# A change to a kernel

A Trainium2 kernel in Tile for eight cores. Each change is traced through the code before it is run; then its result is given, and at the end why.

## The inputs

From the reference program:

~~~python
D_MODEL = 2048
BATCH = 1
SEQ = 512
DEPTH = 1
CHUNK = 64
Q_BLOCK = 128
FOX_HEADS = 8
FOX_HEAD_DIM = 128
GDN_HEADS = 8
GDN_HEAD_DIM = 128
GDN_CONV = 4
D_FF = 5632
FFN_CONV = 3
EPS = 1e-6
FOX_W = FOX_HEADS * FOX_HEAD_DIM
GDN_W = GDN_HEADS * GDN_HEAD_DIM
MIX_W = FOX_W + GDN_W
IN_SIZES = (3 * FOX_W, FOX_HEADS, 3 * GDN_W, GDN_HEADS, GDN_HEADS, GDN_W)
IN_COLS = 3 * FOX_W + FOX_HEADS + 4 * GDN_W + 2 * GDN_HEADS
kernel_name = "hybrid_fox_gdn_convffn_block"
_drawn_inputs = setup_float32
def setup_float32(seed: int = 0) -> dict:
    key = jax.random.key(0)
    ks = jax.random.split(key, 24)
    f32 = jnp.float32
    def nrm(k, shape, s):
        return s * jax.random.normal(k, shape, f32)
    def gain(k, n):
        return 1.0 + 0.05 * jax.random.normal(k, (DEPTH, n), f32)
    dt = jnp.exp(jax.random.uniform(ks[10], (DEPTH, GDN_HEADS), f32,
                                    minval=math.log(1e-3), maxval=math.log(1e-1)))
    return {
        "x": nrm(ks[0], (BATCH, SEQ, D_MODEL), 1.0),
        "c": nrm(ks[1], (BATCH, D_MODEL), 1.0),
        "w_ada": nrm(ks[2], (DEPTH, D_MODEL, 6 * D_MODEL), D_MODEL ** -0.5),
        "b_ada": nrm(ks[3], (DEPTH, 6 * D_MODEL), 0.02),
        "norm_mix_pre": gain(ks[4], D_MODEL),
        "norm_mix_post": gain(ks[5], D_MODEL),
        "w_in": nrm(ks[6], (DEPTH, D_MODEL, IN_COLS), D_MODEL ** -0.5),
        "fox_forget_bias": jax.random.uniform(ks[7], (DEPTH, FOX_HEADS), f32, minval=1.0, maxval=5.0),
        "fox_out_norm": gain(ks[8], FOX_HEAD_DIM),
        "gdn_conv_w": nrm(ks[9], (DEPTH, GDN_CONV, 3 * GDN_W), GDN_CONV ** -0.5),
        "gdn_A_log": jnp.log(jax.random.uniform(ks[11], (DEPTH, GDN_HEADS), f32, minval=1.0, maxval=16.0)),
        "gdn_dt_bias": dt + jnp.log(-jnp.expm1(-dt)),
        "gdn_out_norm": gain(ks[12], GDN_HEAD_DIM),
        "w_out": nrm(ks[13], (DEPTH, MIX_W, D_MODEL), MIX_W ** -0.5),
        "norm_ffn_pre": gain(ks[14], D_MODEL),
        "norm_ffn_post": gain(ks[15], D_MODEL),
        "w_up": nrm(ks[16], (DEPTH, D_MODEL, 2 * D_FF), D_MODEL ** -0.5),
        "ffn_conv_w": nrm(ks[17], (DEPTH, FFN_CONV, 2 * D_FF), FFN_CONV ** -0.5),
        "ffn_conv_b": nrm(ks[18], (DEPTH, 2 * D_FF), 0.02),
        "w_down": nrm(ks[19], (DEPTH, D_FF, D_MODEL), D_FF ** -0.5),
    }
def setup_float32(seed=0):
    import zlib
    import numpy as np
    out = dict(_drawn_inputs(seed))
    spreads = {}
    factors = {'gdn_out_norm': 3.521, 'ffn_conv_b': 5.917}
    for name, (base, spread) in spreads.items():
        noise = np.random.default_rng([zlib.crc32(name.encode()), seed]).standard_normal(out[name].shape)
        drawn = base * np.exp(spread * noise) if base else spread * noise
        out[name] = __import__('jax').numpy.asarray(drawn.astype(out[name].dtype))
    for name, factor in factors.items():
        out[name] = (out[name] * factor).astype(out[name].dtype)
    return out
def setup_inputs():
    return {k: jnp.asarray(v).astype(jnp.bfloat16) for k, v in setup_float32(0).items()}
~~~

## The kernel

This version passes the check below. Parts that the changes do not touch are left out, as marked.

~~~python
import concourse.tile as tile
import concourse.bass as bass
from concourse import mybir
from concourse.kernels.custom_comms.mesh import tile_mesh_einops_device
BF = mybir.dt.bfloat16
F32 = mybir.dt.float32
ALU = mybir.AluOpType
ACT = mybir.ActivationFunctionType
AX = mybir.AxisListType
G8 = [list(range(8))]
EPS = 1e-6
NEG = -30000.0
TH = 256
HOP = 200.0
class Model:
    def __init__(self, start):
        self.free = {k: start for k in ("PE", "ACT", "DVE", "POOL")}
        self.wr, self.rd = {}, {}
        self.step_end = start
    def put(self, kind, cost, out, ins, wait=True):
# ... lines 21 to 30 left out
        end = t + cost
        self.free[kind] = end
# ... lines 33 to 37 left out
        if wait:
# ... lines 39 to 41 left out
class Engine:
    def __init__(self, eng, kind, model, wait=True):
        self.__dict__.update(eng=eng, kind=kind, model=model, wait=wait)
    def cost(self, op, out, ins, kw):
        n = out.free_size()
        psum = any("PSUM" in str(x.space) for x in ins)
        if self.kind == "PE":
            f32 = any(x.dtype == F32 for x in ins)
            return 26.0 + n * (2.1 if f32 else 0.5)
        if self.kind == "ACT":
            return 95.0 + 0.83 * n + (150.0 if hasattr(kw.get("scale"), "shape") else 0.0)
        if self.kind == "POOL":
            return 345.0 + 160.0 * n if kw.get("op") == ALU.pow else 133.0 + 2.1 * n
        small = all(x.dtype == BF for x in ins) and out.dtype == BF and not psum
        if op.startswith("tensor_scalar") or op in ("tensor_copy", "memset"):
            return 70.0 + n * (1.04 if psum else 0.26 if small else 0.52)
        if op == "scalar_tensor_tensor":
            return 130.0 + 1.04 * n
        if "reduce" in op:
            return 70.0 + 1.04 * max(x.free_size() for x in ins)
        return 70.0 + n * (0.52 if small else 1.04)
    def __getattr__(self, op):
        f = getattr(self.eng, op)
        def call(*a, **kw):
            out = kw["out"] if "out" in kw else a[0]
            aps = [x for x in list(a) + list(kw.values()) if hasattr(x, "free_size") and x is not out]
            outs = [out] + ([kw["accum_out"]] if kw.get("accum_out") is not None else [])
            aps = [x for x in aps if not any(x is o for o in outs)]
            def names(xs):
                return [x.name for x in xs if not x.name.rsplit("_", 1)[0] in REGIONS]
            self.model.put(self.kind, self.cost(op, out, aps, kw), names(outs), names(aps), self.wait)
            return f(*a, **kw)
        return call
def input_shard_spec():
    return {}
def kernel(tc, ins, outs):
# ... lines 78 to 83 stand in the diff
    out2 = outs[0][0] if len(outs[0].shape) == 3 else outs[0]
    x2 = ins["x"][0]
    with tc.sbuf_pool(name="w", bufs=1) as pw, tc.sbuf_pool(name="t", bufs=1) as pt, tc.psum_pool(name="pb", bufs=2) as pb, tc.psum_pool(
        name="pm", bufs=6
    ) as pm, tc.manual_schedule(engines={ENG.PE, ENG.Activation, ENG.DVE, ENG.Pool, ENG.SP}):
        def big(shape=(128, 2, 256), dt=F32):
            return pb.tile(list(shape), dt, tag="big", name="big")
        def mx(shape, dt=F32):
            return pm.tile(list(shape), dt, tag="mx", name="mx")
        def mf(shape, dt=F32):
            return pm.tile(list(shape), dt, tag="mx", name="mx")
        def wt(shape, dt, name, tag=None):
            return pw.tile(list(shape), dt, name=name, tag=tag or name)
# ... lines 97 to 100 left out
        SHARED.update({"sq": "b512", "o2": "b512", "bdiag": "b512", "zjk": "b512", "fA1": "b512", "onf": "b512", "ong": "b512", "fin": "b512", "zr": "b512"})
        SHARED.update({"CT": "k8", "qd": "f1k", "ysq3": "k8", "thg": "cth", "ogf": "ogg", "hm": "ysq", "e0": "b512", "bdt2": "f1k", "bdt4": "f1k", "bdt16": "f1k", "bdt32": "f1k"})
        BUFS = {"f1k": 4, "b512": 6, "ub": 3, "k8": 3, "kq": 2, "vsl": 2, "sqq": 2, "gD": 2, "gE": 2, "gDB": 2, "XZ": 7, "Y": 4, "Z0": 2, "dgl": 2, "kr": 2, "aT": 2, "RW": 2, "kt": 2, "UW": 2, "AT": 2, "QH": 2, "LT": 2, "ogg": 2, "thg": 2, "cth": 2, "fp": 1, "fpT": 1, "ysq": 2, "dg": 2, "ysq3": 1, "fs": 1}
        def tt(shape, dt, tag, bufs=None):
            tg = SHARED.get(tag, tag)
            n = BUFS.get(tg, 2 if shape[-1] < 64 else 1)
            return pt.tile(list(shape), dt, name=tag, tag=tg, bufs=n)
        def ag(out, in_, pattern, ns, stream=None, gather=None, **kw):
            model.put("POOL", 500.0, [out.name], [in_.name])
            e = model.wr[out.name]
            model.wr[out.name] = (e[0] + ns, "DMA")
            model.step_end = max(model.step_end, e[0] + ns)
            tile_mesh_einops_device(tc, out, in_, replica_groups=G8, stream=stream, **{gather or "repeat": pattern}, **kw)
        def spread(ps, col, rhs, **kw):
            T.matmul(ps, lhsT=col.to_broadcast([128, 128]), rhs=rhs, **kw)
        def pow_rsq(out, in_, scale, eps=EPS):
            V.tensor_scalar(out=out, in0=in_, scalar1=scale, scalar2=eps, op0=ALU.mult, op1=ALU.add)
            P.tensor_tensor(out=out, in0=out, in1=mhalf[:, 0 : out.shape[-1]], op=ALU.pow)
        xs = wt([128, 4, 2048], BF, "xs")
# ... lines 120 to 122 left out
        slot = {1: 0, 0: 1, 2: 2, 4: 3, 3: 4}
        paced = []
        def load(out, in_, after=None, window=3):
            i = nc.sync.dma_start(out=out, in_=in_)
            if after is None and len(paced) >= window:
                after = paced[-window]
            if after is not None:
                tc.add_manual_dep(i.ins, after.ins.name, mybir.DependencyInfo(mybir.DependencyClass.Sync, mybir.DependencyReason.DATA), reason="pace")
            paced.append(i)
        def load_ada(i, window=3):
# ... lines 133 to 144 left out
        wv = wt([128, 16, 131], BF, "wv")
        def load_wi(j, col, window=3, after=None):
# ... lines 147 to 195 left out
        ident = wt([128, 128], BF, "ident")
# ... lines 197 to 200 left out
        def rows(q, dst0, n, src):
            q.dma_start(out=vr[dst0 : dst0 + n, :], in_=src)
# ... lines 203 to 215 left out
        bds = {1: identf}
# ... lines 217 to 226 left out
        S.activation(e0[:], cT[:], ACT.Tanh, scale=0.5)
        V.scalar_tensor_tensor(out=cS[:], in0=e0[:], scalar=1.0, in1=cT[:], op0=ALU.add, op1=ALU.mult)
        pc = mx([128, 16], BF)
        T.transpose(pc[:, :], cS[:], ident[:16, :16])
        V.tensor_scalar_mul(condz[:, :, 0:1], pc[:].unsqueeze(2), 0.5)
        hT = wt([128, 2, 16, 256], BF, "hT")
        ssq = {}
        def x_square(b):
            ssq[b] = tt([128, 1], F32, "xss")
            jk = hT[:, 1, 8 * b : 8 * b + 8, :].rearrange("p a b -> p (a b)")
            if b % 2 == 0:
                S.activation(jk, xs[:, b, :], ACT.Square, accum_out=ssq[b][:])
            else:
                V.scalar_tensor_tensor(out=jk, in0=xs[:, b, :], scalar=1.0, in1=xs[:, b, :], op0=ALU.mult, op1=ALU.mult, accum_out=ssq[b][:])
        def x_scale(b):
# ... lines 242 to 265 stand in the diff
                    T.matmul(
# ... lines 267 to 272 stand in the diff
        ada_cols(pcol, 2, ada_w[1], True, False)
        pv = mx([128, 46], BF)
        T.transpose(pv[:], vr[:46, :], ident[:46, :46])
# ... lines 276 to 279 left out
        bd8 = bds[8]
        lm = wt([128, 6, 128], BF, "lm")
        for i, s_ in enumerate((1, 2, 4, 8, 16, 32)):
# ... lines 283 to 290 stand in the diff
                V.tensor_scalar_mul(dwt[:, w, j, :], ident[:], vc[:, 34 + 3 * w + j : 35 + 3 * w + j])
        modl = wt([128, 4], F32, "modl")
        modl_done = V.tensor_add(modl[:], pcol[:], vc[:, 16:20])
        modg = wt([128, 8, 4], F32, "modg")
        ag(modg[:], modl[:], "R p f -> S p R f", 900.0)
        more_loads(modl_done)
        triF = wt([128, 256], F32, "triF")
        P.memset(triF[:], 1.0)
        sel(triF[:, 0:128], onesf[:], [[1, 128]], 0, -1, 0.0)
        triU = wt([128, 128], F32, "triU")
        P.tensor_mul(triU[:], triF[:, 0:128], bds[64][:])
        mup = wt([128, 128], F32, "mup")
        P.tensor_scalar(out=mup[:], in0=triU[:], scalar1=-NEG, scalar2=NEG, op0=ALU.mult, op1=ALU.add)
# ... lines 304 to 320 stand in the diff
            V.reduce_sum(m[:], identf[:].rearrange("p (f j) -> p j f", j=16), AX.X)
            V.tensor_copy(row8[:].rearrange("p (f j) -> p f j", j=16), m[:].unsqueeze(1).to_broadcast([128, 8, 16]))
        fc = wt([128, 6, 8], F32, "fc")
        fx = wt([128, 4], F32, "fx")
        def ffn_cols():
            pf = mx([128, 7, 8], BF)
            for i in range(5):
                T.transpose(pf[:, i, :], vr2[:, 128 * i : 128 * i + 128], ident[:8, :8])
            T.transpose(pf[:64, 5, :], vr2[:, 640:704], ident[:8, :8])
            T.transpose(pf[:, 6, :], vr2[:, 576:704], ident[:8, :8])
# ... lines 331 to 342 left out
        def ada_rows(w):
            ps = mx([128, 256])
# ... lines 345 to 351 left out
        done = {("h", 0): 18700.0, ("w", 1): 18300.0, ("w", "fab"): 18300.0, ("x", 2): 21000.0, ("x", 3): 22500.0, ("w", 0): 25500.0, ("w", 2): 28400.0, ("w", "v"): 31300.0}
        done.update({("w", 4): 34200.0, ("w", 5): 37100.0, ("w", 3): 40000.0, ("ada", 2): 43500.0, ("ada", 4): 50500.0, ("ada", 3): 53500.0})
        model.free.update(PE=18600.0, ACT=21000.0, DVE=21000.0, POOL=20000.0)
        model.step_end = 0.0
        def mark(ev, lat=0.0):
            done[ev] = max(model.step_end, model.free["PE"]) + HOP + lat
        def run(streams):
            live = [[0.0, g, None] for g in streams]
            while live:
                best, soon = None, None
                now = model.free["PE"]
                for s in live:
                    if s[2] is not None:
                        if s[2] not in done:
                            continue
                        s[0] = max(s[0], done[s[2]])
                        s[2] = None
                    if s[0] <= now + 50.0:
                        best = s
                        break
                    if soon is None or s[0] < soon[0]:
                        soon = s
                if best is None:
                    assert soon is not None, [s[2] for s in live]
                    best = soon
                    model.free["PE"] = max(now, soon[0])
# ... lines 378 to 387 stand in the diff
                    best[0] = max(model.free["PE"], model.step_end + HOP)
                else:
                    best[0] = model.free["PE"]
# ... lines 391 to 398 left out
        og = wt([128, 2, 8, 2, 256], BF, "og", tag="xs")
        def mm_fm(ps, h, j):
            for k in range(16):
                T.matmul(ps[:], lhsT=wi[:, j, k, :], rhs=hT[:, h, k, :], start=(k == 0), stop=(k == 15))
                if k % 2:
                    yield 270, 0
        def proj_j(h, j):
            yield "need", "w", j
            ps = big([128, 256])
# ... lines 408 to 410 left out
        def proj_fab(h):
            yield "need", "w", "fab"
            ps = mx([128, 2, 4])
# ... lines 414 to 421 left out
        def proj_tok(b):
            yield "need", "w", "v"
            ps = big([128, 128])
# ... lines 425 to 430 left out
        def proj_f(h, j):
            sl = slice(TH * h, TH * h + TH)
            yield "need", "w", j
            ps = big([128, 256])
# ... lines 435 to 447 left out
        be = wt([128, 4], F32, "be")
        hbe = wt([128, 4], F32, "hbe")
        def gates(h):
            yield "need", "fab", h
            c = slice(2 * h, 2 * h + 2)
            zz = tt([128, 2, 2], F32, "zz")
            V.tensor_scalar(out=zz[:, :, 0], in0=fab[:, c, 0], scalar1=hs[:, 0:1], scalar2=-1.0, op0=ALU.add, op1=ALU.mult)
            V.tensor_scalar(out=zz[:, :, 1], in0=fab[:, c, 1], scalar1=hs[:, 2:3], scalar2=None, op0=ALU.add)
            ab = tt([128, 2, 2], F32, "zab")
            V.scalar_tensor_tensor(out=ab[:], in0=zz[:], scalar=-1.0, in1=zz[:], op0=ALU.mult, op1=ALU.max)
            S.activation(ab[:], ab[:], ACT.Exp, scale=-1.0)
            tb = tt([128, 2], F32, "tbe")
            S.activation(tb[:], fab[:, c, 2], ACT.Tanh, scale=0.5)
            V.tensor_scalar(out=be[:, c], in0=tb[:], scalar1=0.5, scalar2=0.5, op0=ALU.mult, op1=ALU.add)
            V.tensor_scalar_mul(hbe[:, c], be[:, c], 0.5)
            S.activation(ab[:], ab[:], ACT.Ln, bias=1.0)
            sp = tt([128, 2, 2], F32, "sp")
            V.scalar_tensor_tensor(out=sp[:], in0=zz[:], scalar=0.0, in1=ab[:], op0=ALU.max, op1=ALU.add)
            V.tensor_scalar_mul(gcol[:, c], sp[:, :, 1], negA[:])
            V.tensor_scalar_mul(lf[:, c], sp[:, :, 0], -1.0)
            mark(("gates", h), 2600)
            yield 0, 0
        def bc(col, n=128):
            return col.unsqueeze(2).to_broadcast([128, col.shape[1], n])
        def mb(m):
            return m.unsqueeze(1).to_broadcast([128, 2, 128])
        dk = {}
        def decay(h):
            yield "need", "gates", h
            g = gcol[:, 2 * h : 2 * h + 2]
            bh = be[:, 2 * h : 2 * h + 2]
# ... lines 479 to 506 stand in the diff
            V.tensor_mul(bk[:], bh, rk[:])
            yield 0, 1
            pbt = mx([128, 2, 128])
            for b in range(2):
                spread(pbt[:, b], bk[:, b : b + 1], ident[:], start=True, stop=True)
            DB = tt([128, 2, 128], F32, "gDB")
# ... lines 513 to 523 stand in the diff
        def pre(h):
            kq = tt([128, 2, 2, 128], BF, "kq")
            vs = tt([128, 256], BF, "vsl")
            sqq = tt([128, 256], BF, "sqq")
            rk = tt([128, 2], F32, "rk")
            cv[h] = (kq, vs, sqq, rk)
            for j in (1, 0, 2):
# ... lines 531 to 533 left out
                acc = mx([128, 256])
# ... lines 535 to 537 left out
                S.activation(th[:], acc[:], ACT.Tanh, scale=0.5)
                yield 530, 0
                if j == 2:
                    V.scalar_tensor_tensor(out=vs[:], in0=th[:], scalar=1.0, in1=acc[:], op0=ALU.add, op1=ALU.mult)
# ... lines 542 to 555 left out
                ps = mx([128, 2])
# ... lines 557 to 562 left out
        def rows(h):
            yield "need", "kq", h, 1
            kq, vs, sqq, rk = cv[h]
            pk = mx([128, 2, 128], BF)
            for b in range(2):
                T.transpose(pk[:, b, :], kq[:, b, 0, :], ident[:])
            kr = tt([128, 2, 128], BF, "kr")
            VX.tensor_copy(kr[:], pk[:])
            yield "need", "dk", h
            D, E, DB, dgl, beg, tl2 = dk[h]
            pkk = mx([128, 2, 128])
# ... lines 574 to 576 left out
            for b in range(2):
                V.scalar_tensor_tensor(out=LT[:, b], in0=pkk[:, b], scalar=rk[:, b : b + 1], in1=DB[:, b], op0=ALU.mult, op1=ALU.mult)
# ... lines 579 to 581 left out
            V.tensor_sub(Z0[:], mb(ident[:]), CT[:, 0])
            V.tensor_mul(CT[:, 1], LT[:], mb(lm[:, 1, :]))
# ... lines 584 to 596 stand in the diff
                T.transpose(pv[:, b, :], vs[:, 128 * b : 128 * b + 128], ident[:])
            V.tensor_mul(RW[:, :, 0:128], pv[:], bc(hbe[:, 2 * h : 2 * h + 2]))
            gd["RW", h] = RW
            mark(("RW", h))
            yield "need", "kq", h, 0
            pkq = mx([128, 2, 128])
            for b in range(2):
                T.matmul(pkq[:, b], lhsT=kq[:, b, 0, :], rhs=kq[:, b, 1, :], start=True, stop=True)
# ... lines 605 to 610 stand in the diff
            mark(("aT", h))
            yield 0, 0
        def inverse(h, b):
            yield "need", "lt", h
            CT, Z0 = gd[h, "L"]
            def out(o, i, scale=1.0):
                if b:
                    S.mul(o, i, scale)
                elif scale == 1.0:
                    V.tensor_copy(o, i)
                else:
                    V.tensor_scalar_mul(o, i, scale)
            Z = Z0[:, b, :]
            px = mx([128, 128], BF)
            T.transpose(px[:], Z, ident[:])
            XZ = tt([128, 2, 128], BF, "XZ")
            out(XZ[:, 0], px[:])
# ... lines 628 to 650 left out
            RW, UW = gd_rw(h)
# ... lines 652 to 656 left out
            RW, kt, aT, qd = gd[h]
            dgl = dk[h][3]
# ... lines 659 to 674 left out
        def gdn(h):
# ... lines 676 to 679 left out
            RW, kt, aT, qd = gd[h]
# ... lines 681 to 704 left out
            S.activation(o2[:], po[:], ACT.Square)
            if h == 0:
                step(3)
                mark(("S", h))
            og_ = tt([128, 256], F32, "ogg")
            VX.scalar_tensor_tensor(out=og_[:], in0=po[:], scalar=hgain[:], in1=gsn[:, sl], op0=ALU.mult, op1=ALU.mult)
            yield 300, 1
            pr = mx([128, 2])
# ... lines 713 to 718 left out
            p2 = mx([128, 256])
            for b in range(2):
                spread(p2[:, 128 * b : 128 * b + 128], rc[:, b : b + 1], identf[:], start=True, stop=True)
            on = tt([128, 256], BF, "ong")
            V.tensor_mul(on[:], og_[:], p2[:])
            ag(og[:, h, :, 1, :], on[:], "R p f -> S p R f", 2500.0, stream="g")
            mark(("og", h, 1))
            yield 500, 0
        def fox_cum(h):
            sl = slice(TH * h, TH * h + TH)
            pc_ = mf([128, 256])
            spread(pc_[:], lf[:, 2 * h : 2 * h + 1], triF[:], start=True, stop=False)
            spread(pc_[:, 128:256], lf[:, 2 * h + 1 : 2 * h + 2], triF[:, 0:128], start=False, stop=True)
            if h == 0:
                V.tensor_copy(cumb[:, sl], pc_[:])
            else:
                V.tensor_scalar(out=cumb[:, sl], in0=pc_[:], scalar1=cumb[:, TH * h - 1 : TH * h], scalar2=None, op0=ALU.add)
# ... lines 736 to 741 stand in the diff
            yield from fox_cum(h)
            mark(("cum", h))
# ... lines 744 to 748 left out
            for qq in range(2):
                qi = 2 * h + qq
                n = 128 * (qi + 1)
                ps = mf([128, 512])
                T.matmul(ps[:, 0:n], lhsT=qT[:, 128 * qi : 128 * qi + 128], rhs=kT[:, 0:n], start=True, stop=False)
                T.matmul(ps[:, n - 128 : n], lhsT=ident[:], rhs=mqk[:], start=False, stop=True)
                s = tt([128, 512], F32, "fs")
                V.scalar_tensor_tensor(out=s[:, 0:n], in0=ps[:, 0:n], scalar=128.0**-0.5, in1=cumb[:, 0:n], op0=ALU.mult, op1=ALU.subtract)
# ... lines 757 to 772 left out
            S.activation(o2[:], po[:], ACT.Square)
            V.scalar_tensor_tensor(out=ls[:], in0=ls[:], scalar=EPS, in1=ls[:], op0=ALU.mult, op1=ALU.mult)
# ... lines 775 to 780 left out
            P.tensor_tensor(out=rc[:], in0=rc[:], in1=mhalf[:, 0:2], op=ALU.pow)
# ... lines 782 to 784 left out
            p2 = mf([128, 256])
            for b in range(2):
                spread(p2[:, 128 * b : 128 * b + 128], rc[:, b : b + 1], identf[:], start=True, stop=True)
            on = tt([128, 256], BF, "onf")
            V.tensor_mul(on[:], og_[:], p2[:])
            ag(og[:, h, :, 0, :], on[:], "R p f -> S p R f", 2500.0, stream="f")
            mark(("og", h, 0))
            yield 500, 0
        xoT = wt([128, 2, 512], BF, "xoT")
        mcol = wt([128, 6], F32, "mcol")
        W = {}
        x2c = wt([128, 4], F32, "x2c")
        def mods():
            yield "need", "ada", 2
            for f in range(2):
                px = mx([128, 512], BF)
                for b in range(4):
                    T.transpose(px[:, 128 * b : 128 * b + 128], xo[:, b, 128 * f : 128 * f + 128], ident[:])
                V.tensor_copy(xoT[:, f, :], px[:])
                yield 270, 500
            p2 = mx([128, 4])
            for f in range(2):
                xq = tt([128, 512], BF, "ysq")
                S.activation(xq[:], xoT[:, f, :], ACT.Square)
                yield 0, 1
                for b in range(4):
                    T.matmul(p2[:, b : b + 1], lhsT=xq[:, 128 * b : 128 * b + 128], rhs=ones[:, 0:1], start=(f == 0 and b == 0), stop=(f == 1 and b == 3))
                yield 200, 0
            V.tensor_copy(x2c[:], p2[:])
            pcl = tt([128, 6], F32, "pclm")
            for j, i in enumerate((2, 4, 3)):
                yield "need", "ada", i
                pq = mx([128, 2])
                ada_cols(pq, 0, ada_w[i], True, True)
                V.tensor_copy(pcl[:, 2 * j : 2 * j + 2], pq[:])
                yield 200, 0
            V.tensor_add(mcol[:, 0:2], pcl[:, 0:2], vc[:, 20:22])
            V.tensor_mul(mcol[:, 0:2], mcol[:, 0:2], vc[:, 28:30])
            V.tensor_add(mcol[:, 2:4], pcl[:, 2:4], vc[:, 24:26])
            V.scalar_tensor_tensor(out=mcol[:, 2:4], in0=mcol[:, 2:4], scalar=1.0, in1=vc[:, 30:32], op0=ALU.add, op1=ALU.mult)
            V.tensor_add(mcol[:, 4:6], pcl[:, 4:6], vc[:, 22:24])
            mark(("mods",))
            load_up()
            ffn_cols()
            row_sums()
            yield 500, 0
        def gate_f():
# ... lines 832 to 841 left out
            g1 = wt([16, 256], F32, "gfrow")
# ... lines 843 to 847 left out
        def stage_d(h):
# ... lines 849 to 885 left out
            ag(s8[:], s1[:].rearrange("p q b -> p (q b)"), "R p f -> S p R f", 900.0)
            yield 300, 2800
            st = tt([128, 4, 2], F32, "s2")
            V.tensor_reduce(out=st[:].rearrange("p q b -> p (q b)"), in_=s8[:].rearrange("p r b -> p b r"), axis=AX.X, op=ALU.add)
# ... lines 890 to 892 left out
            pr1 = mx([128, 256])
            for b in range(2):
                spread(pr1[:, 128 * b : 128 * b + 128], r1[:, b : b + 1], identf[:], start=True, stop=True)
            u = tt([128, 2], F32, "r2u")
            V.tensor_mul(u[:], st[:, 2], r1[:])
            V.scalar_tensor_tensor(out=u[:], in0=st[:, 1], scalar=2.0, in1=u[:], op0=ALU.mult, op1=ALU.add)
            V.tensor_mul(u[:], u[:], r1[:])
            V.tensor_add(u[:], u[:], st[:, 3])
# ... lines 901 to 930 stand in the diff
                px = mx([128, 4, 128])
                for b in range(4):
                    T.transpose(px[:, b, :], x1T[:, f, 128 * b : 128 * b + 128], identf[:])
                    if b % 2:
                        yield 500, 0
                V.tensor_copy(xr[:, :, 128 * f : 128 * f + 128], px[:])
            yield 0, 600
            for b in range(4):
                ag(x1r[:, b, :], xr[:, b, :], "R (S p) n -> S (R p) n", 1300.0, stream=("x", b), gather="rearrange")
            W["x1r"] = x1r
            mark(("x1r",))
        def load_up():
            wu = wt([128, 16, 2, 640], BF, "wu", tag="wu")
            wux = wt([128, 16, 2, 64], BF, "wux", tag="wv")
            wuv = ins["w_up"][0].rearrange("(k p) (g c) -> p k g c", p=128, g=2)
            for c0, n, s in ((0, 256, 8), (256, 384, 4)):
                for g in range(2):
                    for kk in range(0, 16, s):
                        load(wu[:, kk : kk + s, g, c0 : c0 + n], wuv[:, kk : kk + s, g, bass.ds(pid * 704 + c0, n)], window=2)
            for g in range(2):
                load(wux[:, :, g, :], wuv[:, :, g, bass.ds(pid * 704 + 640, 64)], window=2)
            W.update(wu=wu, wux=wux)
        def load_down():
            yield "need", "h2", 0
            yield "need", "proj", 1
            wd = wt([128, 6, 2048], BF, "wd", tag="wi")
            for k in range(6):
                n = 128 if k < 5 else 64
                load(wd[:n, k, :], ins["w_down"][0, bass.ds(pid * 704 + 128 * k, n), :], window=2)
            W["wd"] = wd
            yield 0, 0
        act = wt([128, 6, 512], BF, "act")
        def conv3(j, ub):
# ... lines 964 to 968 left out
            V.tensor_scalar(out=a[:], in0=ub[:, 2 : 2 + TH], scalar1=w[2], scalar2=w[3], op0=ALU.mult, op1=ALU.add)
            for i in (1, 0):
                V.scalar_tensor_tensor(out=a[:], in0=ub[:, i : i + TH], scalar=w[i], in1=a[:], op0=ALU.mult, op1=ALU.add)
            return a
        def up(h):
            sl = slice(TH * h, TH * h + TH)
            yield "need", "h2", h
            for i in range(6):
# ... lines 977 to 989 stand in the diff
                    S.copy(ub[:, 2 : 2 + TH], ps[:])
                    if h == 0:
                        V.tensor_copy(ut[:, j, :], ub[:, TH : TH + 2])
                    accs.append(conv3(j, ub))
                n = 64 if i == 5 else 128
                th = tt([128, 256], F32, "gsl")
                S.activation(th[:n], accs[0][:n], ACT.Tanh, scale=0.5)
                if i == 5:
                    vs = tt([64, 256], F32, "vsh")
                    S.copy(vs[:], accs[0][64:128, :])
                    val = vs[:]
                else:
# ... lines 1002 to 1027 stand in the diff
            yield "need", "zr", b
            yield "need", "x1r"
            zr = zr_[b]
            jk = tt([128, 256], BF, "zjk")
            ss = tt([128, 1], F32, "zss")
            S.activation(jk[:], zr[:], ACT.Square, accum_out=ss[:])
            pr = mx([128, 1])
            T.matmul(pr[:], lhsT=row8[:], rhs=ss[:], start=True, stop=True)
            rr = tt([128, 1], F32, "zrr")
            pow_rsq(rr[:], pr[:], 1.0 / 2048)
# ... lines 1038 to 1048 stand in the diff
            jk = [tt([128, 2048], BF, "k8") for _ in range(2)]
# ... lines 1050 to 1077 stand in the diff
            yield from proj_j(h, 1)
            yield from proj_fab(h)
            yield from proj_j(h, 0)
            yield from proj_j(h, 2)
            for b in (2 * h, 2 * h + 1):
                yield from proj_tok(b)
        def proj_x(h):
            yield "need", "h", h
            for j in (4, 5, 3):
                yield from proj_f(h, j)
# ... lines 1088 to 1096 stand in the diff
~~~

## The check

Each version is built for the chip and then run in the instruction-level simulator with its race detector on. The run must end, and the outputs must be finite and agree with the reference within bounds. A version can fail by a data race, a semaphore race, a deadlock, NaN or inf, wrong values, a read of memory that it has not written, or a refusal by the build. The simulator fills memory that was never written with NaN and refuses most reads of bytes that still belong to an earlier tile. Tile gives a tile its slot at its first write; tiles of one tag take their slots in the order in which the code first writes them, while other ready work may be reordered; a deadlock over slots is found when the kernel is built. The race detector takes semaphore waits and drains, with what follows from them, as order. Queue order serves between TensorE's matmuls and transposes, except in the row-tile case below; on another engine it does not order a compute instruction's write after an earlier compute instruction's read, whatever the distance. It also counts as data races, when nothing orders them, two engines on one PSUM bank and 32-partition quadrant, reads included; two matmuls from different row tiles of one tiling mode into one bank and quadrant; and two Pool instructions in which different Q7 cores both read or both write the same 16 partitions, the cores being counted from each operand's start partition. A wait on an engine's compute instruction covers its earlier compute instructions. Most reads of SBUF or PSUM bytes last written under another tensor's name are refused, padding included.

## Change 1, to the kernel above

~~~diff
--- before.py
+++ after.py
@@ -78,6 +78,7 @@
     nc = tc.nc
     model = Model(0.0)
     V, S, P, T = Engine(nc.vector, "DVE", model), Engine(nc.scalar, "ACT", model), Engine(nc.gpsimd, "POOL", model), Engine(nc.tensor, "PE", model)
+    PX = Engine(nc.gpsimd, "POOL", model, wait=False)
     VX, SX = Engine(nc.vector, "DVE", model, wait=False), Engine(nc.scalar, "ACT", model, wait=False)
     ENG = mybir.EngineType
     pid = nc.sync.partition_id()
@@ -242,24 +243,16 @@
             rr = tt([128, 1], F32, "xrr")
             pow_rsq(rr[:], ssq[b][:], 1.0 / 2048)
             V.tensor_scalar_mul(xs[:, b, :], xs[:, b, :], rr[:])
-        def x_transpose(h, k4):
-            px = (mx if k4 % 2 else big)([128, 4, 256], BF)
-            for kk in range(4):
-                x_transpose_one(h, k4, kk, px)
-            return px
         def x_transpose_one(h, k4, kk, px):
             for b in range(2):
-                T.transpose(px[:, kk, 128 * b : 128 * b + 128], xs[:, 2 * h + b, 128 * (4 * k4 + kk) : 128 * (4 * k4 + kk) + 128], ident[:])
-        def x_out(h, k4, px):
-            for kk in range(4):
-                x_out_one(h, k4, kk, px)
-        def x_out_one(h, k4, kk, px):
+                T.transpose(px[:, 128 * b : 128 * b + 128], xs[:, 2 * h + b, 128 * (4 * k4 + kk) : 128 * (4 * k4 + kk) + 128], ident[:])
+        def x_out_one(h, k4, kk, px, eng):
             k = 4 * k4 + kk
             d = hT[:, h, k, :]
-            if k4 % 2:
-                S.activation(d, px[:, kk, :], ACT.Identity, scale=gsc[:, k : k + 1], bias=modg[:, k // 2, k % 2 : k % 2 + 1])
+            if eng is S:
+                S.activation(d, px, ACT.Identity, scale=gsc[:, k : k + 1], bias=modg[:, k // 2, k % 2 : k % 2 + 1])
             else:
-                V.tensor_scalar(out=d, in0=px[:, kk, :], scalar1=gsc[:, k : k + 1], scalar2=modg[:, k // 2, k % 2 : k % 2 + 1], op0=ALU.mult, op1=ALU.add)
+                eng.tensor_scalar(out=d, in0=px, scalar1=gsc[:, k : k + 1], scalar2=modg[:, k // 2, k % 2 : k % 2 + 1], op0=ALU.mult, op1=ALU.add)
         def ada_cols(ps, j0, w, first, last):
             for k in range(16):
                 for f in range(2):
@@ -267,6 +260,10 @@
                         ps[:, j0 + f : j0 + f + 1], lhsT=w[:, k, 128 * f : 128 * f + 128], rhs=condz[:, k, 0:1],
                         start=(first and k == 0 and f == 0), stop=(last and k == 15 and f == 1),
                     )
+        def warm(n):
+            pw_ = mx([128, 512])
+            for _ in range(n):
+                T.matmul(pw_[:], lhsT=ident[:], rhs=xs[:, 0, 0:512], start=True, stop=True)
         x_square(0)
         x_square(1)
         pcol = mx([128, 4])
@@ -283,8 +280,16 @@
             P.tensor_sub(lm[:, i, :], bds[2 * s_][:], bds[s_][:])
         vc = wt([128, 46], F32, "vc")
         V.tensor_copy(vc[:], pv[:])
-        px0 = [x_transpose(0, k4) for k4 in range(4)]
+        cuts = [(0, 4, V), (4, 4, S), (8, 4, V), (12, 3, S), (15, 1, V)]
+        px0 = []
+        for i, (k0, n, _) in enumerate(cuts):
+            px = (mx if i % 2 or i == 4 else big)([128, 4, 256], BF)
+            for kk in range(n):
+                x_transpose_one(0, 0, k0 + kk, px[:, kk])
+            px0.append(px)
+        warm(4)
         ada_cols(pcol, 0, ada_w[0], False, True)
+        warm(8)
         dwt = early[:, 1024:2560].rearrange("p (w j d) -> p w j d", w=4, j=3)
         for j in (1, 0, 2):
             for w in range(4):
@@ -304,17 +309,14 @@
         mqk = wt([128, 128], BF, "mqk")
         P.memset(mqk[:], 0.0)
         sel(mqk[:], mqk[:], [[-1, 128]], 0, 1, NEG)
-        ind = wt([128, 2], F32, "ind")
-        P.memset(ind[:], 0.0)
-        P.memset(ind[0:64, 0:1], 1.0)
-        P.memset(ind[64:128, 1:2], 1.0)
         gsc = wt([128, 16], F32, "gsc")
         V.scalar_tensor_tensor(
             out=gsc[:].rearrange("p (r f) -> p r f", f=2), in0=modg[:, :, 2:4], scalar=1.0,
             in1=vc[:, 0:16].rearrange("p (r f) -> p r f", f=2), op0=ALU.add, op1=ALU.mult,
         )
-        for k4 in range(4):
-            x_out(0, k4, px0[k4])
+        for (k0, n, eng), px in zip(cuts, px0):
+            for kk in range(n):
+                x_out_one(0, 0, k0 + kk, px[:, kk], eng)
         row8 = wt([128, 128], F32, "row8", tag="bd8")
         def row_sums():
             m = tt([128, 16], F32, "r16")
@@ -378,10 +380,13 @@
                 model.step_end = 0.0
                 with nc.named_scope(best[1].__name__):
                     r = next(best[1], None)
+                print("STEP %-10s pe %.2f->%.2f dve %.2f act %.2f pool %.2f end %.2f"%(best[1].__name__, now/1e3+8.3, model.free["PE"]/1e3+8.3, model.free["DVE"]/1e3+8.3, model.free["ACT"]/1e3+8.3, model.free["POOL"]/1e3+8.3, model.step_end/1e3+8.3), r)
                 if r is None:
                     live.remove(best)
                     continue
-                if r[0] == "need":
+                if r[0] == "on":
+                    best[0] = max(model.free["PE"], model.free[r[1]])
+                elif r[0] == "need":
                     best[2] = r[1:]
                     best[0] = max(best[0], model.free["PE"])
                 elif r[1]:
@@ -479,28 +484,18 @@
             pg = mx([128, 2, 128])
             for b in range(2):
                 spread(pg[:, b], g[:, b : b + 1], triU[:], start=True, stop=True)
-            pcl = mx([128, 8])
-            T.matmul(pcl[:, 0:2], lhsT=triU[:], rhs=g, start=True, stop=True)
-            T.matmul(pcl[:, 2:4], lhsT=bds[64][:], rhs=g, start=True, stop=True)
-            for b in range(2):
-                spread(pcl[:, 4 + 2 * b : 6 + 2 * b], g[:, b : b + 1], ind[:], start=True, stop=True)
+            pcl = mx([128, 2])
+            T.matmul(pcl[:], lhsT=triU[:], rhs=g, start=True, stop=True)
             D = tt([128, 2, 128], F32, "gD")
+            ncl = tt([128, 2], F32, "ncl")
+            V.tensor_scalar_mul(ncl[:], pcl[:], -1.0)
             V.tensor_add(D[:], pg[:], mb(mup[:]))
-            ncl = tt([128, 2], F32, "ncl")
-            V.tensor_scalar_mul(ncl[:], pcl[:, 0:2], -1.0)
-            cl = tt([128, 8], F32, "cl")
-            V.tensor_copy(cl[:], pcl[:])
             for b in range(2):
                 S.activation(D[:, b], D[:, b], ACT.Exp, bias=ncl[:, b : b + 1])
-            tl = tt([128, 2], F32, "tl")
-            VX.tensor_sub(tl[:], cl[:, 2:4], cl[:, 0:2])
             E = x1T[:, 1, TH * h : TH * h + TH].rearrange("p (b t) -> p b t", b=2)
             SX.activation(E, pg[:], ACT.Exp)
-            SX.activation(tl[:], tl[:], ACT.Exp)
-            egl = tt([128, 4], F32, "egl")
-            SX.activation(egl[:], cl[:, 4:8], ACT.Exp)
             beg = tt([128, 2], F32, "beg")
-            SX.activation(beg[:], cl[:, 0:2], ACT.Exp)
+            SX.activation(beg[:], ncl[:], ACT.Exp, scale=-1.0)
             yield "need", "kn", h
             rk = cv[h][3]
             bk = tt([128, 2], BF, "bk")
@@ -513,11 +508,11 @@
             V.tensor_mul(DB[:], pbt[:], D[:])
             mark(("dk", h))
             VX.scalar_tensor_tensor(out=beg[:], in0=beg[:], scalar=-1.0, in1=bk[:], op0=ALU.mult, op1=ALU.mult)
-            VX.tensor_mul(tl[:], tl[:], rk[:])
             tl2 = tt([128, 2, 2], F32, "tl2")
-            VX.tensor_mul(tl2[:], bc(tl[:], 2), ind[:].unsqueeze(1).to_broadcast([128, 2, 2]))
+            VX.tensor_mul(tl2[:], D[:].rearrange("p b (c t) -> p b c t", c=2)[:, :, :, 63], bc(rk[:], 2))
+            egl = E.rearrange("p b (c t) -> p (b c) t", c=2)[:, :, 63]
             dgl = tt([128, 4, 128], BF, "dgl")
-            VX.tensor_mul(dgl[:], ident[:].unsqueeze(1).to_broadcast([128, 4, 128]), bc(egl[:]))
+            PX.tensor_mul(dgl[:], ident[:].unsqueeze(1).to_broadcast([128, 4, 128]), bc(egl))
             dk[h] = (D, E, DB, dgl, beg, tl2)
             yield 130, 0
         cv = {}
@@ -584,13 +579,14 @@
             gd[h, "L"] = (CT, Z0)
             mark(("lt", h))
             for i in range(2, 6):
+                yield "on", "DVE"
                 VX.tensor_mul(CT[:, i], LT[:], mb(lm[:, i, :]))
-            yield 0, 1
+            yield "on", "DVE"
             RW = tt([128, 2, 256], BF, "RW")
             VX.tensor_mul(RW[:, :, 128:256], kr[:], bc(beg[:]))
             kt = tt([128, 2, 2, 128], BF, "kt")
             for b in range(2):
-                VX.tensor_mul(kt[:, b], kr[:, b].unsqueeze(1).to_broadcast([128, 2, 128]), bc(tl2[:, b, :]))
+                PX.tensor_mul(kt[:, b], kr[:, b].unsqueeze(1).to_broadcast([128, 2, 128]), bc(tl2[:, b, :]))
             yield "need", "vs", h
             pv = mx([128, 2, 128], BF)
             for b in range(2):
@@ -605,6 +601,7 @@
             aT = tt([128, 2, 128], BF, "aT")
             for b in range(2):
                 V.scalar_tensor_tensor(out=aT[:, b], in0=pkq[:, b], scalar=rk[:, b : b + 1], in1=D[:, b], op0=ALU.mult, op1=ALU.mult)
+            yield "on", "DVE"
             qd = x1T[:, 0, TH * h : TH * h + TH].rearrange("p (b t) -> p b t", b=2)
             VX.tensor_mul(qd, kq[:, :, 1, :], E)
             gd[h] = (RW, kt, aT, qd)
@@ -736,6 +733,7 @@
             yield 900, 0
         def fox(h):
             yield "need", "gates", h
+            yield "need", "lt", h
             if h:
                 yield "need", "og", 0, 0
                 yield "need", "og", 0, 1
@@ -901,30 +899,30 @@
             V.tensor_scalar_max(u[:], u[:], 0.0)
             r2 = tt([128, 2], F32, "r2")
             pow_rsq(r2[:], u[:], 1.0 / 2048)
-            yield 0, 1
             V.tensor_mul(ym[:], ym[:], pr1[:].unsqueeze(1).to_broadcast([128, 2, 256]))
             V.tensor_add(x1T[:, :, sl], ym[:], xoT[:, :, sl])
             mark(("x1", h))
-            yield 500, 1
+            yield 0, 1
+            yield "need", "proj", h
             pr2 = mx([128, 256])
             for b in range(2):
                 spread(pr2[:, 128 * b : 128 * b + 128], r2[:, b : b + 1], identf[:], start=True, stop=True)
             hm = tt([128, 2, 256], BF, "hm")
+            hv = hT[:, h].rearrange("p (r f) t -> p r f t", f=2)
             for f in range(2):
                 t = tt([128, 256], F32, "hmt")
                 V.scalar_tensor_tensor(out=t[:], in0=x1T[:, f, sl], scalar=mcol[:, 2 + f : 3 + f], in1=pr2[:], op0=ALU.mult, op1=ALU.mult)
                 S.activation(hm[:, f, :], t[:], ACT.Identity, bias=mcol[:, 4 + f : 5 + f])
+                ag(hv[:, :, f], hm[:, f], "R p t -> S p R t", 2700.0, stream=("h", f))
+            mark(("h2", h), -1500.0)
             yield 500, 0
-            yield "need", "proj", h
-            ag(hT[:, h].rearrange("p (r f) t -> p r f t", f=2), hm[:], "R p f t -> S p R f t", 4200.0, stream="h")
-            mark(("h2", h))
         def x1_rows():
             yield "need", "x1", 1
             yield "need", "g1"
             yield "need", "h2", 1
             gafb = wt([128, 256], F32, "gafb")
             W["gafb"] = gafb
-            ag(gafb[:], W["g1"][:], "R p f -> S (R p) f", 1300.0, stream="h")
+            ag(gafb[:], W["g1"][:], "R p f -> S (R p) f", 1300.0, stream="m")
             x1r = wt([128, 4, 256], F32, "x1r", tag="cbuf")
             xr = wt([128, 4, 256], F32, "x1t", tag="wo")
             for f in range(2):
@@ -977,13 +975,14 @@
                 accs = []
                 for j in ([10] if i == 5 else [i, 5 + i]):
                     ps = big([128, 256])
-                    for k in range(16):
+                    for kk in range(16):
+                        k = 2 * (kk % 8) + kk // 8
                         if j == 10:
                             w = W["wux"][:, k].rearrange("p a b -> p (a b)")
                         else:
                             w = W["wu"][:, k, j // 5, 128 * (j % 5) : 128 * (j % 5) + 128]
-                        T.matmul(ps[:], lhsT=w, rhs=hT[:, h, k, :], start=(k == 0), stop=(k == 15))
-                        if k % 2:
+                        T.matmul(ps[:], lhsT=w, rhs=hT[:, h, k, :], start=(kk == 0), stop=(kk == 15))
+                        if kk % 2:
                             yield 270, 0
                     ub = tt([128, 2 + TH], BF, "ub")
                     V.tensor_copy(ub[:, 0:2], ut[:, j, :])
@@ -1002,26 +1001,40 @@
                     val = accs[1][:]
                 V.scalar_tensor_tensor(out=th[:n], in0=th[:n], scalar=1.0, in1=accs[0][:n], op0=ALU.add, op1=ALU.mult)
                 V.tensor_mul(act[:n, i, sl], th[:n], val)
+                if i == 4:
+                    mark(("act4", h))
             mark(("act", h))
         zr_ = {}
+        late = []
         def down(b):
-            yield "need", "act", b // 2
+            yield "need", "act4", b // 2
             zs = tt([128, 2048], BF, "k8")
             zr = tt([128, 256], BF, "zr")
+            ps = []
+            def mm(c, k):
+                n = 128 if k < 5 else 64
+                T.matmul(ps[c][:], lhsT=act[:n, k, 128 * b : 128 * b + 128], rhs=W["wd"][:n, k, 512 * c : 512 * c + 512], start=(k == 0), stop=(k == 5))
+            def out(c):
+                if c % 2:
+                    S.copy(zs[:, 512 * c : 512 * c + 512], ps[c][:])
+                    n = 64 * (c // 2)
+                    ag(zr[n : n + 64], zs[:, 1024 * (c // 2) : 1024 * (c // 2) + 1024], "R (S p) (f n) -> S (f p) n", 3200.0, stream=("r", c // 2), gather="reduce", op=ALU.add, sizes={"f": 4})
+                else:
+                    V.tensor_copy(zs[:, 512 * c : 512 * c + 512], ps[c][:])
             for c in range(4):
-                ps = mx([128, 512])
-                for k in range(6):
-                    n = 128 if k < 5 else 64
-                    T.matmul(ps[:], lhsT=act[:n, k, 128 * b : 128 * b + 128], rhs=W["wd"][:n, k, 512 * c : 512 * c + 512], start=(k == 0), stop=(k == 5))
+                ps.append(mx([128, 512]))
+                for k in range(5 if b % 2 == 0 else 6):
+                    mm(c, k)
                     if k % 2:
                         yield 530, 0
-                if c % 2:
-                    S.copy(zs[:, 512 * c : 512 * c + 512], ps[:])
-                else:
-                    V.tensor_copy(zs[:, 512 * c : 512 * c + 512], ps[:])
-                if c % 2:
-                    n = 64 * (c // 2)
-                    ag(zr[n : n + 64], zs[:, 1024 * (c // 2) : 1024 * (c // 2) + 1024], "R (S p) (f n) -> S (f p) n", 4000.0, stream=("r", c // 2), gather="reduce", op=ALU.add, sizes={"f": 4})
+                if b % 2:
+                    out(c)
+            if b % 2 == 0:
+                yield "need", "act", b // 2
+                for c in range(4):
+                    mm(c, 5)
+                    out(c)
+                    yield 270, 0
             zr_[b] = zr
             mark(("zr", b))
         def out_rows(b):
@@ -1038,11 +1051,17 @@
             t = tt([128, 256], F32, "zt")
             V.scalar_tensor_tensor(out=t[:], in0=zr[:], scalar=rr[:], in1=W["gafb"][:], op0=ALU.mult, op1=ALU.mult)
             fin = tt([128, 256], BF, "fin")
-            V.tensor_add(fin[:], t[:], W["x1r"][:, b, :])
+            last = V.tensor_add(fin[:], t[:], W["x1r"][:, b, :])
             fg = tt([128, 8, 256], BF, "k8")
             ag(fg[:], fin[:], "R (f p) n -> S (p f) R n", 2500.0, stream="o", sizes={"f": 8})
             ov = out2[128 * b : 128 * b + 128, :].rearrange("(r p) (f n) -> p f r n", r=8, f=8)
-            nc.sync.dma_start(out=ov, in_=fg[:])
+            if b == 2:
+                late.append((ov, fg))
+                return
+            for o, g in late + [(ov, fg)]:
+                i = nc.sync.dma_start(out=o, in_=g[:])
+                if b == 3:
+                    tc.add_manual_dep(i.ins, last.ins.name, mybir.DependencyInfo(mybir.DependencyClass.Sync, mybir.DependencyReason.DATA), reason="order")
             yield 100, 0
         def x_in1():
             s2 = tt([128, 8], F32, "xss2")
@@ -1050,28 +1069,35 @@
             for c in range(4):
                 cs = slice(512 * c, 512 * c + 512)
                 yield "need", "x", 2
+                yield "on", "ACT"
                 S.activation(jk[0][:, cs], xs[:, 2, cs], ACT.Square, accum_out=s2[:, c : c + 1])
                 yield 0, 1
                 if c == 0:
                     yield "need", "x", 3
                     yield "need", "kn", 0
-                V.scalar_tensor_tensor(out=jk[1][:, cs], in0=xs[:, 3, cs], scalar=1.0, in1=xs[:, 3, cs], op0=ALU.mult, op1=ALU.mult, accum_out=s2[:, 4 + c : 5 + c])
+                if c % 2:
+                    yield "on", "DVE"
+                    V.scalar_tensor_tensor(out=jk[1][:, cs], in0=xs[:, 3, cs], scalar=1.0, in1=xs[:, 3, cs], op0=ALU.mult, op1=ALU.mult, accum_out=s2[:, 4 + c : 5 + c])
+                else:
+                    yield "on", "ACT"
+                    S.activation(jk[1][:, cs], xs[:, 3, cs], ACT.Square, accum_out=s2[:, 4 + c : 5 + c])
                 yield 0, 1
             sm = tt([128, 2], F32, "xsm")
             V.reduce_sum(sm[:], s2[:].rearrange("p (b c) -> p b c", c=4), AX.X)
             pow_rsq(sm[:], sm[:], 1.0 / 2048)
             yield 0, 1
             for b in range(2):
+                yield "on", "DVE"
                 V.tensor_scalar_mul(xs[:, 2 + b, :], xs[:, 2 + b, :], sm[:, b : b + 1])
             yield 0, 1
             for k4 in range(4):
                 px = (mx if k4 % 2 else big)([128, 4, 256], BF)
                 for kk in range(4):
-                    x_transpose_one(1, k4, kk, px)
+                    x_transpose_one(1, k4, kk, px[:, kk])
                     yield 270, 0
                 for kk in range(4):
-                    x_out_one(1, k4, kk, px)
-                    yield 0, 0
+                    yield "on", "DVE" if k4 % 2 else "ACT"
+                    x_out_one(1, k4, kk, px[:, kk], V if k4 % 2 else S)
             mark(("h", 1))
         def proj(h):
             yield "need", "h", h
@@ -1088,9 +1114,10 @@
             mark(("proj", h))
         run(
             [
-                pre(0), gates(0), decay(0), gdn(0), inverse(0, 0), inverse(0, 1), rows(0), stage_d(0), mods(), fox(0),
+                pre(0), gates(0), decay(0), gdn(0), inverse(0, 0), inverse(0, 1), rows(0), stage_d(0), fox(0), mods(),
                 pre(1), gates(1), decay(1), gdn(1), inverse(1, 0), inverse(1, 1), rows(1), stage_d(1), fox(1),
                 x1_rows(), out_rows(0), out_rows(1), out_rows(2), out_rows(3), gate_f(), load_down(),
-                x_in1(), proj(0), proj_x(0), proj(1), proj_x(1), up(0), down(0), down(1), up(1), down(2), down(3),
+                proj(0), proj_x(0), x_in1(), proj(1), proj_x(1), up(0), down(0), down(1), up(1), down(2), down(3),
             ]
         )
+        print("MODEL", {k: round(v/1e3+8.3,1) for k,v in done.items()})
~~~

### Trace

1. Hunks in order.
   - `PX` wraps `nc.gpsimd` with `wait=False`.
   - `x_transpose` and `x_out` go. `x_out_one` takes an engine, and `warm` writes an `mx` tile.
   - `cuts` splits the 16 `x_transpose_one` calls over five PSUM tiles.
   - `ind` goes.
   - `run` prints and handles `"on"`.
   - `decay` drops `cl`, `tl` and `egl` tiles. `dgl` and `kt` move to Pool.
   - `rows` yields inside the `CT` loop, and `fox` needs `lt`.
   - `stage_d` gathers `hm` in two halves. `gafb` uses stream `"m"`.
   - `up` permutes k.
   - `down` holds four `mx` tiles for even b.
   - `out_rows(2)` defers its store.
   - `x_in1` spreads work between ACT and DVE, and the stream list is reordered.

2. Prologue slots. `big` has 2 slots and cuts 0 and 2 take them. `mx` has 6: `pcol`, cuts 1, 3 and 4, and two `warm` tiles make 6. `pc` and `pv` have already been read by the V lines. If the slot of `warm(8)` had to come from `pcol`, its last reader `modl_done` needs both `ada_cols` calls and `vc`, which all precede `warm(8)`. There is no cycle.

3. Prologue data. Each cut is `[128,4,256]` BF, 2048 bytes, one bank. Cuts of n = 4, 4, 4, 3, 1 give k 0-3, 4-7, 8-11, 12-14 and 15, all 16. `x_out_one` reads only the same `range(n)`, so unwritten parts of cuts 3 and 4 stay unread. One engine reads each bank. `warm` reads `ident` and `xs`, which the transposes just read, and nobody reads its output. `pcol`'s group stays open in another bank, so `warm`'s start flags cannot clear its bits: the Trainium skill's PSUM page confines the clear to the written bank.

4. Does `decay` still compute the same numbers? `pg[p,b,t]` is the cumulative g within a 64-token chunk, since `triU` is masked by `bds[64]`. So `E` at t=63 of chunk c is exp of the chunk total, formerly `spread(..., ind)`. `E.rearrange("p b (c t) -> p (b c) t", c=2)[:, :, 63]` has offsets 63, 127, 191, 255 and shape [128,4], in the old `4 + 2*b + c` order. `D[p,b,t]` is exp(cl_t - cl_p + mup). `mup` is 0 where `triU` is 1 and -30000 elsewhere. At t = 64c+63 this is exp(total - cl_p) for p in chunk c and 0 otherwise, which is the old `tl*ind`. Multiplying by `bc(rk[:], 2)` gives [128,2,2]. `beg` is exp(-ncl), the old exp(cl). Values agree.

5. Are the new Pool operands legal and written? `dgl` reads `ident` and `E` inside `x1T`; `kt` reads `kr` and `tl2`. All are SBUF, and partitions start at 0, so each Q7 core keeps its own 16. `E` is written by the ACT line earlier in `decay`, `tl2` by DVE. `x1T` is overwritten only in `stage_d`, emitted much later, and Tile records the Pool read. `PX`'s `wait=False` goes only to the model's `put`, not to real waits.

6. `yield "on", "DVE"` after `mark(("lt", h))`: can `inverse` be emitted before `CT[:, i]` is written? Formerly all of i = 2..5 came in one step. Now `rows` is ready again at DVE free, about T, while `lt` is done at T+200. So `CT[:, 2]` (about 203 ns) is emitted first. `rows` is next ready at T+203, and the first `inverse` step (transpose and copy) goes at T+200. Each later `inverse` step waits out a PE op, a copy and a 200 ns hop, during which `rows` can be picked. The level loop (628-650) is left out, so the exact index read per step is unseen. On the printed timing `rows` stays ahead, for h=1 as well, but this is a residual risk.

7. `stage_d`. `hv[:, :, f]` is [128,8,256] and the in-part [128,256] fits "R p t -> S p R t", the same form as "R p f -> S p R f" used for `og`. The halves land on k = 2r+f, disjoint. `yield "need", "proj", h` now stands before both, so readers of `hT` are emitted earlier. `mark(..., -1500.0)` alters only model time; the event is set after both gathers are emitted. In `up`, kk 0-7 gives k 0, 2 ... 14 and kk 8-15 gives 1, 3 ... 15; start and stop follow kk.

8. `down`. For odd b, `mm(c, 5)` reads `act[:64,5]`, yet the only need is `act4`. Could it precede the i=5 write? After `mark(("act4", h))`, `up(h)` goes on to i=5 without yielding, then yields `270, 0`, which makes it ready at PE free. It stands before `down` in the list, so `down` is not picked until `up(h)` ends, after `mark(("act", h))`. That closes it.

9. `down` slots. Even b holds 4 of 6 `mx` tiles across yields. `out_rows` holds one with no yield before `pow_rsq`, `x1_rows` one `px`. `stage_d` now reads `pr1` and `pr2` with no yield after the spreads. The usual sum is at most 6. Late `fox(1)` or `gdn(1)` overlap depends on omitted lines, but `up(0)`'s roughly 27 us of PE comes first. Groups sit in separate banks, each started at k=0.

10. `out_rows(2)` returns before its store, so `fg(2)` stays live until b=3. `k8` has 3 slots: `fg(2)`, `fg(3)`, and one for a `zs`. `zs(3)` is read by its reduces before `zr` 3 is marked, so no cycle. `zr` 2 is marked before `zr` 3 and `out_rows(2)` stands first, so `late` is filled. `last` returns an instruction as `modl_done` does. The DVE add does not depend on those stores.

11. `x_in1`. `jk[1]` and `s2` columns are disjoint between ACT and DVE. It holds one `big` tile over `"on"` yields; a projection may take the second. Could `proj(0)` preempt `proj_x(0)` mid-tile and want a third? `("w","v")` is due at 31300 and `("w",4)` at 34200, so `proj(0)` has its weights first and runs through. `proj(1)` needs `("h",1)`, marked after `x_in1` ends.

12. Leftovers. `"on"` keys ACT and DVE exist in `model.free`. `ind` has no printed use left. SBUF only shrinks.

13. Weighing: no certain fault was found. The riskiest access is the `inverse` read of `CT[:, i]`, closed by model timing around `mark(("lt", h))`. Second is slot pressure on `mx` and `big`, which would be a build deadlock. The forecast is a pass.

Verdict before the run: it passes the check (chance of passing: 77 in 100).

### Result

The version deadlocked.

~~~text
concourse.bass_interp.DeadlockException: Deadlock detected!
Tile og_429 (needed by I-1342, InstRemoteDMABroadcastHostgenTriggerAnt from custom_comms/mesh.py::135) is waiting for a slot of tag 'xs' of pool 'w' (bufs=1); all of that tag's slots are held by xs_110.
Tile wux_1241 (needed by I-1254, InstDMACopy from kernel.py::127) is waiting for a slot of tag 'wv' of pool 'w' (bufs=1); all of that tag's slots are held by wv_121.
If the tiles on a line above must be live at the same time, raise bufs= for their tag or give some of them another tag.
Core 0, ins I-1255, InstDMACopy from kernel.py::127 deadlocked waiting for instruction I-1254, InstDMACopy from kernel.py::127 to start in instruction I-1255
Core 0, ins I-1343, InstRegisterAlu from custom_comms/mesh.py::135 deadlocked waiting for instruction I-1342, InstRemoteDMABroadcastHostgenTriggerAnt from custom_comms/mesh.py::135 to start in instruction I-1343
Core 0, ins I-1345, InstRemoteDMABroadcastHostgenTriggerAnt from custom_comms/mesh.py::144 deadlocked waiting for instruction I-1342, InstRemoteDMABroadcastHostgenTriggerAnt from custom_comms/mesh.py::135 to complete in instruction I-1345
Core 0, ins I-1345, InstRemoteDMABroadcastHostgenTriggerAnt from custom_comms/mesh.py::144 deadlocked waiting for instruction I-1343, InstRegisterAlu from custom_comms/mesh.py::135 to start in instruction I-1345
Core 0, ins I-1346, InstRemoteWaitInc from custom_comms/mesh.py::156 deadlocked waiting for instruction I-1345, InstRemoteDMABroadcastHostgenTriggerAnt from custom_comms/mesh.py::144 to complete in instruction I-1346
Core 0, ins I-1346, InstRemoteWaitInc from custom_comms/mesh.py::156 deadlocked waiting for instruction I-1342, InstRemoteDMABroadcastHostgenTriggerAnt from custom_comms/mesh.py::135 to start in instruction I-1346
[cut]
~~~

## Trying a fix

The `og_429` line and the I-1342 to I-1346 lines belong together: a gather into `og` waits for `xs_110`, its tag-mate with `bufs=1`. `x_in1` is the last printed reader of `xs`, yet the first `ag(og[...])` asks for no event from it. The change lists `x_in1` after `proj(0)` and `proj_x(0)` and adds `"on"` yields, so likely that gather is emitted first. Pool then stops in front of `x_in1`'s `pow_rsq`, or of another Pool result ahead of its transposes on PE, and `xs` is never freed. The `wux_1241` line (I-1254, I-1255) looks like a victim: `wv_121` is read by `proj(1)`, which needs `("h", 1)`. The message is cut before the closing link. The first gather must follow `("h", 1)`, in `gdn(0)` and `fox(0)` alike; this keeps the new order.

~~~diff
--- before.py
+++ after.py
@@ -719,4 +719,6 @@
             on = tt([128, 256], BF, "ong")
             V.tensor_mul(on[:], og_[:], p2[:])
+            if h == 0:
+                yield "need", "h", 1
             ag(og[:, h, :, 1, :], on[:], "R p f -> S p R f", 2500.0, stream="g")
             mark(("og", h, 1))
@@ -786,4 +788,6 @@
             on = tt([128, 256], BF, "onf")
             V.tensor_mul(on[:], og_[:], p2[:])
+            if h == 0:
+                yield "need", "h", 1
             ag(og[:, h, :, 0, :], on[:], "R p f -> S p R f", 2500.0, stream="f")
             mark(("og", h, 0))
~~~

Both first writers of `og` now follow the last transposes of `xs` on every queue, and `x_in1` needs only loads and `("kn", 0)`, so no event cycle arises. While waiting, `ong` and `onf` hold two of six `b512` slots and no PSUM. The `wux` load may still wait for `proj(1)`, but no printed PE work of `proj(1)` needs a later SP load. The moved emission order could expose pressure on `mx` or `big`, or the unseen `CT` order. Chance of passing: 66 in 100.

The patched version passed the check.

The pass confirms that the first `og` gathers lacked an order after `x_in1`, and that the wait of `wux`, left as it was, only followed. Whether Pool or PE closed the circle was a guess and stays open. The patch cures the fault for the check; neither hunk was tested alone, and it was not run on a chip. The h = 0 gathers are now emitted only after `x_in1` ends; they could not have been sent before its last read of `xs` in any case. `load_up` still has no event from `proj(1)`.

## Why change 1 failed

The rule that decides the case is the check's: Tile gives a tile its slot at its first write. With one slot, that write waits for every reader of the old tile, so where `tc.manual_schedule` fixes the order of the engines, as here, no reader, nor anything it depends on, may be emitted behind work on the same queue that itself waits for the write.

Before the change `x_in1` stood ahead of `proj(0)` in the stream list and had no `"on"` yields. No printed event kept it ahead of the gathers, only that place and the model's timing. The run does not show which part of the change let a gather be emitted first: the new place of `x_in1`, its yields, or the other moved streams, such as `fox(0)` ahead of `mods()`.

On a chip. The build stops while the instructions are being ordered, so no program exists and nothing reaches a chip.

The trace in hindsight. No step traced the reuse of single-slot `pw` tags. Step 1 recorded only that "the stream list is reordered". Step 11 noted that `proj(1)` waits for `x_in1`, but did not ask which first write into the slot of `xs` must wait as well. The trace did not ask what moving a generator back and adding `yield "on"` do to the slot of `xs`. The printed line `og = wt([128, 2, 8, 2, 256], BF, "og", tag="xs")`, with gathers in `gdn` and `fox` that stand behind no printed need on `("h", 1)`, was enough to raise the question.

Step 13 forecast a pass and ranked the slot risk on `mx` and `big`, while the tag at fault was `xs`. Step 12's "SBUF only shrinks" concerns space and could not answer a question of order. The patched version passed with the slots of `mx` and `big` and the `CT` loop of step 6 as the change left them, so neither stopped it.

To carry over. When generators of a hand-ordered schedule are moved or given new yields, check every later tile that reuses a `bufs=1` tag: an explicit event should put its first write after the last emitted read of the tile it replaces, unless nothing ahead of that read, on any queue, can wait for the write.
